# A change to a kernel

A Trainium2 kernel in raw Bass. Each change is traced through the code before it is run; then its result is given, and at the end why.

## The inputs

From the reference program:

~~~python
D_MODEL = 1024
BATCH = 1
SEQ = 512
DEPTH = 2
DEC_BATCH = 1
DEC_SEQ = 64
PAST_LEN = 256
CHUNK = 64
Q_BLOCK = 128
ROPE_THETA = 10000.0
NORM_EPS = 1e-6
NEG_INF = -1e30
A_HEADS = 8
A_D_NOPE = 64
A_D_ROPE = 32
A_D_QK = A_D_NOPE + A_D_ROPE
A_D_V = 64
A_D_CQ = 256
A_D_C = 128
A_COLS = A_D_CQ + A_D_C + A_D_ROPE
B_HEADS = 8
B_HD = 64
B_WIDTH = B_HEADS * B_HD
B_W_LORA = 64
B_A_LORA = 64
B_G_LORA = 128
B_PROJ = 3 * B_WIDTH + B_W_LORA + B_A_LORA + B_G_LORA
B_LN_EPS = 64e-5
C_HEADS = 8
C_KV_HEADS = 2
C_HD = 64
C_IDX_HEADS = 8
C_IDX_D = 64
C_TOPK = 256
C_COLS = C_HEADS * C_HD + 2 * C_KV_HEADS * C_HD + C_IDX_HEADS * C_IDX_D + C_IDX_D + C_IDX_HEADS
D_GROUPS = 4
D_WIDTH = 512
D_SPAN = 128
D_COLS = 2 * D_WIDTH
PEER_HEADS = 8
PEER_N_KEYS = 128
PEER_N_EXPERTS = PEER_N_KEYS * PEER_N_KEYS
PEER_DK = 128
PEER_TOPK = 16
PEER_BLOCK = 128
L0_IN = A_COLS + B_PROJ
L1_IN = C_COLS + D_COLS
L0_OUT_IN = A_HEADS * A_D_V + B_WIDTH
L1_OUT_IN = C_HEADS * C_HD + D_WIDTH
~~~

The reference program's inputs, by name, type and shape:

~~~text
x_prompt: float32 [1, 512, 1024]
x_sample: float32 [1, 64, 1024]
cache_a_ckv: float32 [1, 256, 128]
cache_a_krope: float32 [1, 256, 32]
state_b_wkv: float32 [1, 8, 64, 64]
state_b_shift: float32 [1, 1792]
cache_c_k: float32 [1, 256, 2, 64]
cache_c_v: float32 [1, 256, 2, 64]
cache_c_kidx: float32 [1, 256, 64]
l0_norm_mix: float32 [1024]
l0_w_in: float32 [1024, 2208]
a_q_norm: float32 [256]
a_w_uq: float32 [256, 768]
a_kv_norm: float32 [128]
a_w_ukv: float32 [128, 1024]
a_q_gain: float32 [96]
a_k_gain: float32 [96]
b_mu: float32 [1792]
b_w0: float32 [512]
b_w2: float32 [64, 512]
b_a0: float32 [512]
b_a2: float32 [64, 512]
b_g2: float32 [128, 512]
b_kk: float32 [512]
b_ka: float32 [512]
b_rk: float32 [8, 64]
b_ln_g: float32 [512]
b_ln_b: float32 [512]
l0_w_out: float32 [1024, 1024]
l0_norm_ffn: float32 [1024]
l0_peer_wq: float32 [1024, 1024]
l0_peer_keys: float32 [8, 2, 128, 64]
l0_peer_u: float32 [16384, 1024]
l0_peer_v: float32 [16384, 1024]
l1_norm_mix: float32 [1024]
l1_w_in: float32 [1024, 2376]
c_q_gain: float32 [64]
c_k_gain: float32 [64]
c_kidx_gain: float32 [64]
d_ln_g: float32 [512]
d_ln_b: float32 [512]
d_ws: float32 [4, 128, 128]
d_bs: float32 [4, 128]
l1_w_out: float32 [1024, 1024]
l1_norm_ffn: float32 [1024]
l1_peer_wq: float32 [1024, 1024]
l1_peer_keys: float32 [8, 2, 128, 64]
l1_peer_u: float32 [16384, 1024]
l1_peer_v: float32 [16384, 1024]
~~~

## The kernel

This version passes the check below. Parts that the changes do not touch are left out, as marked.

~~~python
from contextlib import ExitStack
import numpy as np
import concourse.bass as bass
from concourse import mybir
P = 128
F32 = mybir.dt.float32
U32 = mybir.dt.uint32
ALU = mybir.AluOpType
ACT = mybir.ActivationFunctionType
AX = mybir.AxisListType
D = 1024
KD = D // P
SEQ, DEC, PAST = 512, 64, 256
NT = 5
TOK = SEQ + DEC
PADT = NT * P
KT7 = 7
EPS = 1e-6
NEG = -1e30
AH, ANOPE, AROPE, AQK, AV = 8, 64, 32, 96, 64
ACQ, AC = 256, 128
ACOLS = ACQ + AC + AROPE
BH, BHD, BW = 8, 64, 512
BT = 14
# ... lines 25 to 31 left out
DW = 512
# ... lines 33 to 39 left out
class Signal:
    def __init__(self, handle):
        self.h, self.base = handle, 0
    def at(self, n):
        return self.base + n
    def end(self, n):
        self.base += n
class Chain:
    def __init__(self, eng, signal, base=0):
        self.eng, self.s, self.base, self.n = eng, signal, base, 0
# ... lines 50 to 52 left out
    def __call__(self, ins):
        ins.then_inc(self.s.h, 1)
        self.n += 1
        self.eng.wait_ge(self.s.h, self.s.at(self.base + self.n))
class Roots:
    half = None
    def __init__(self, sig):
        self.asked, self.done, self.n = sig("roots_asked"), sig("roots_done"), 0
    def send(self, ins):
        ins.then_inc(self.asked.h, 1)
        self.n += 1
        return self.n
    def get(self, dve, n=None):
        dve.wait_ge(self.done.h, self.done.at(n or self.n))
    def ask(self, dve, ins):
        self.send(ins)
        self.get(dve)
    def give(self, pool, i, ap):
        pool.wait_ge(self.asked.h, self.asked.at(i + 1))
        half = self.half[:, 0:1]
        half = half.broadcast_to(list(ap.shape)) if len(ap.shape) == 2 else half
        pool.tensor_tensor(ap, ap, half, ALU.pow).then_inc(self.done.h, 1)
    def end(self):
        self.asked.end(self.n), self.done.end(self.n)
class Room:
    def __init__(self, flat):
        self.flat, self.at = flat, 0
    def take(self, *shape):
        n = int(np.prod(shape))
        v = self.flat[:, self.at:self.at + n]
        self.at += n
        assert self.at <= self.flat.shape[1]
        if len(shape) == 1:
            return v
        names = "abcd"[:len(shape)]
        return v.rearrange(f"p ({' '.join(names)}) -> p {' '.join(names)}", **dict(zip(names[1:], shape[1:])))
OWN = 3 * (CCOLS + 2 * DW) + 4096 + D + 83
SIDE = OWN - 2 * NT * 512
def encoder(nc, io):
    ctx = ExitStack()
    with ctx:
        def sb(stack, name, shape, dt=F32):
            return stack.enter_context(nc.sbuf_tensor(name, shape, dt))
        names = {}
        def sig(name):
            if name not in names:
                names[name] = Signal(ctx.enter_context(nc.semaphore(name)))
            return names[name]
        pairs = [ctx.enter_context(nc.psum_tensor(f"banks{i}", [P, 1024], F32)) for i in range(4)]
        bank = [pairs[i // 2][:, 512 * (i % 2):512 * (i % 2) + 512] for i in range(8)]
        X = sb(ctx, "X", [P, NT, D])
        IDN = sb(ctx, "IDN", [P, 130])
        ident = IDN[:, 0:128]
        Roots.half = IDN[:, 128:129]
        own = sb(ctx, "own", [P, OWN])
        ring = sb(ctx, "ring", [P, RING, 2 * D])
        wide = ring[:, :, :].rearrange("p r n -> p (r n)")
        side = own[:, 0:SIDE]
        done = Room(own[:, SIDE:])
        OC, OBT = done.take(NT, 512), done.take(4, PADT)
        lo = ExitStack()
        CST = sb(lo, "CST", [P, 1408])
        BV = sb(lo, "BV", [P, V_MU + BT])
        MIX = sb(lo, "MIX", [P, BT + 4 + 40])
# ... lines 117 to 198 stand in the diff
                E = sb(st, f"E{tag}", [P, 3, 512])
                ET = sb(st, f"ET{tag}", [P, 2, 512])
                nmx = sb(st, f"nmx{tag}", [P, 3, 1])
                den = sb(st, f"den{tag}", [P, 3, 1])
                rden = sb(st, f"rden{tag}", [P, 2, 1])
                sc, so, mx, ex, tr, pt, rd, pv, fi = (sig(n) for n in (
                    "scores", "masked", "maxima", "exped", "probs_turned", "probs_copied", "sums_inverted",
                    "weighted", "heads_out"))
                every = (sc, so, mx, ex, tr, pt, rd, pv, fi)
                units = [(h, j) for h in range(AH) for j in range(NT)]
                N = len(units)
                with nc.Block() as block:
                    if prefetch:
                        @block.sync
                        def _(sp):
                            prefetch(sp)
                    @block.tensor
                    def _(pe):
# ... lines 217 to 223 left out
                        def turn(u):
# ... lines 225 to 228 left out
                            for k in range(QT_KEYS[j]):
                                mm = pe.transpose(bank[3 + u % 2][:, k * P:(k + 1) * P],
                                                  E[:, u % 3, k * P:(k + 1) * P], ident)
                            mm.then_inc(tr.h, 1)
                        def weigh(u):
# ... lines 234 to 237 left out
                            for k in range(QT_KEYS[j]):
                                mm = pe.matmul(bank[5 + u % 2][:, 0:64], ET[:, u % 2, k * P:(k + 1) * P],
                                               V_of(h // 4, h, QT_FIRST[j] + k),
                                               start=(k == 0), stop=(k == QT_KEYS[j] - 1))
                            mm.then_inc(pv.h, 1)
# ... lines 243 to 252 left out
                    def _(dve):
                        def soft(u):
                            h, j = units[u]
                            n, s = QT_KEYS[j] * P, u % 3
                            dve.wait_ge(sc.h, sc.at(u + 1))
                            if u >= 3:
                                dve.wait_ge(ex.h, ex.at(u - 2))
                            dve.scalar_tensor_tensor(S[:, s, 0:n], bank[u % 3][:, 0:n], scale, SEL[:, j, 0:n],
                                                     ALU.mult, ALU.add).then_inc(so.h, 1)
                            dve.wait_ge(so.h, so.at(u + 1))
                            dve.tensor_reduce(nmx[:, s, :], S[:, s, 0:n], AX.X, ALU.max, negate=True).then_inc(mx.h, 1)
                        def finish(u):
                            h, j = units[u]
                            dve.wait_ge(ex.h, ex.at(u + 1))
                            dve.reciprocal(rden[:, u % 2, :], den[:, u % 3, :]).then_inc(rd.h, 1)
                            dve.wait_ge(rd.h, rd.at(u + 1))
                            dve.wait_ge(pv.h, pv.at(u + 1))
                            dve.tensor_scalar(OUT[:, j, h * 64:h * 64 + 64], bank[5 + u % 2][:, 0:64],
                                              rden[:, u % 2, :], None, ALU.mult).then_inc(fi.h, 1)
                        soft(0)
                        soft(1)
                        for u in range(N):
                            if u + 2 < N:
                                soft(u + 2)
                            if u >= 1:
                                finish(u - 1)
                        finish(N - 1)
                    @block.scalar
                    def _(act):
                        def expo(u):
                            h, j = units[u]
                            n, s = QT_KEYS[j] * P, u % 3
                            act.wait_ge(mx.h, mx.at(u + 1))
                            if u >= 3:
                                act.wait_ge(tr.h, tr.at(u - 2))
                                act.wait_ge(rd.h, rd.at(u - 2))
                            act.activation(E[:, s, 0:n], S[:, s, 0:n], ACT.Exp, bias=nmx[:, s, :],
                                           accum_out=den[:, s, :]).then_inc(ex.h, 1)
                        def copy(u):
                            h, j = units[u]
                            n = QT_KEYS[j] * P
                            act.wait_ge(tr.h, tr.at(u + 1))
                            if u >= 2:
                                act.wait_ge(pv.h, pv.at(u - 1))
                            act.activation(ET[:, u % 2, 0:n], bank[3 + u % 2][:, 0:n], ACT.Copy).then_inc(pt.h, 1)
                        expo(0)
                        for u in range(N):
                            if u + 1 < N:
                                expo(u + 1)
                            copy(u)
                for s in every:
                    s.end(N)
        SH = sb(lo, "SH", [P, 3, BT])
        l0 = ExitStack()
        PA = sb(l0, "PA", [P, NT, ACOLS])
        PB = sb(l0, "PB", [P, BT, TOK])
        big, by = Room(wide), Room(side)
# ... lines 310 to 316 stand in the diff
                  prefetch=lambda sp: sp.dma_start(CST[:, :], io["cst"]).then_inc(sig("constants_loaded").h, 16))
        rwkv(nc, io, sb, sig, bank, CST, BV, MIX, IDN, wide, side, PA, PB, OBT, X)
        l0.close()
        lo.close()
# ... lines 321 to 327 stand in the diff
        if t % 2:
            order.append(("b", n))
            n += 1
    order += [("lift", 0), ("b", n), ("lift", 1)]
    n += 1
    for u in range(NU):
        while n < min(2 * BT, 7 + 2 * u):
            order.append(("b", n))
            n += 1
        order.append(("turn", u))
        if u + 2 < NU:
            order.append(("lift", u + 2))
    order += [("b", i) for i in range(n, 2 * BT)]
    return order
HALF = TOK // 2
UNITS = [("q", t, [0, 1, 2, 3, 6][t]) for t in range(NT)] + [("k", k, k) for k in range(KT7)]
# ... lines 344 to 356 stand in the diff
    WA = at_start.take(KD, ACOLS)
    spare = Room(OBT.rearrange("p f n -> p (f n)"))
    in_x = Room(X[:, :, :].rearrange("p t d -> p (t d)"))
# ... lines 360 to 373 stand in the diff
    small, lifts_in = sig("small_loaded"), sig("lift_weights_loaded")
    bv, om, sh = sig("vectors_loaded"), sig("mix_ready"), sig("shifted")
# ... lines 376 to 394 stand in the diff
        "lifted", "lifted_copied", "rotated", "heads_turned", "heads_copied"))
    roots = Roots(sig)
    order = front_order()
    slab_of = {f: i for i, (a, n) in enumerate(SLABS) for f in range(a, a + n)}
    def after(i):
        f, n = SLABS[i]
        return NT + 2 * (f + n)
# ... lines 402 to 407 stand in the diff
            sp.wait_ge(mm_.h, mm_.at(after(0)))
            sp.dma_start(MSK, io["mask"]).then_inc(ml.h, 16)
            for i in range(4, len(SLABS)):
                prior = max(j for j in range(i) if HOMES[j] == HOMES[i])
                sp.wait_ge(mm_.h, mm_.at(after(prior)))
                slab(sp, i)
                if i == 4:
                    sp.wait_ge(cn.h, cn.at(2 * NT))
                    for t in range(4):
                        r = slice(t * P, (t + 1) * P)
                        sp.dma_start(io["out_a_ckv_p"][0, r, :], PA[:, t, ACQ:ACQ + AC]).then_inc(stored.h, 16)
                        sp.dma_start(io["out_a_krope_p"][0, r, :], PA[:, t, ACQ + AC:]).then_inc(stored.h, 16)
                    sp.dma_start(io["out_a_ckv_s"][0], PA[0:DEC, 4, ACQ:ACQ + AC]).then_inc(stored.h, 16)
                    sp.dma_start(io["out_a_krope_s"][0], PA[0:DEC, 4, ACQ + AC:]).then_inc(stored.h, 16)
            sp.wait_ge(border.h, border.at(16 + BT))
            sp.dma_start(io["out_b_shift_p"], SH[:, 1, :]).then_inc(stored.h, 16)
            sp.dma_start(io["out_b_shift_s"], SH[:, 2, :]).then_inc(stored.h, 16)
            sp.wait_ge(ml.h, ml.at(16))
            sp.wait_ge(stored.h, stored.at(192))
# ... lines 427 to 435 stand in the diff
                        m = pe.matmul(bank[i % 2][:, 0:ACOLS], XT[:, k, i * P:(i + 1) * P], WA[:, k, :],
                                      start=(k == 0), stop=(k == KD - 1))
                    m.then_inc(mm_.h, 1)
                elif what == "b":
                    f, half = i // 2, i % 2
                    s = slab_of[f]
                    first = SLABS[s][0]
# ... lines 443 to 445 left out
                    pe.wait_ge(ev.h, ev.at(NT + i - 1))
# ... lines 447 to 451 left out
                elif what == "turn_in":
# ... lines 453 to 457 left out
                    m.then_inc(tr.h, 1)
                elif what == "lift":
                    kind, t, kt = UNITS[i]
                    if i == 0:
                        pe.wait_ge(lat.h, lat.at(2 * NT))
                        pe.wait_ge(lifts_in.h, lifts_in.at(32))
                        pe.wait_ge(small.h, small.at(48))
                    else:
                        pe.wait_ge(cp.h, cp.at(i))
                    for b in range(2):
                        dst = bank[2 + b]
# ... lines 469 to 472 left out
                        else:
                            m = pe.matmul(dst[:, :], LT[:, t * P:(t + 1) * P], wukv[:, b * 512:(b + 1) * 512],
                                          start=True, stop=True)
                    m.then_inc(up.h, 1)
                else:
                    pe.wait_ge(ro.h, ro.at(i + 1))
                    if i >= 2:
                        pe.wait_ge(e2.h, e2.at(2 * (i - 1)))
                    for h in range(AH):
                        m = pe.transpose(bank[4 + 2 * (i % 2) + h // 4][0:AQK, (h % 4) * P:(h % 4 + 1) * P],
                                         Y[:, i % 3, h, :], ident)
# ... lines 484 to 495 stand in the diff
                                       accum_out=ss[:, j, i:i + 1]).then_inc(sq.h, 1)
                elif what == "b":
                    f, b = i // 2, bank[(NT + i) % 2]
                    raw, half = RAW[:, f % 2, :], slice(HALF * (i % 2), HALF * (i % 2) + HALF)
                    if i == 0:
                        act.wait_ge(om.h, om.at(1))
                    act.wait_ge(mm_.h, mm_.at(NT + i + 1))
# ... lines 503 to 509 left out
                    act.activation(PB[:, f, half], b[:, 0:HALF], ACT.Copy, scale=omu[:, f:f + 1]).then_inc(ev.h, 1)
                elif what == "turn_in":
                    act.wait_ge(tr.h, tr.at(i + 1))
# ... lines 513 to 516 left out
                    act.activation(LT[:, kt * P:(kt + 1) * P], b[:, 256:384], ACT.Copy).then_inc(lat.h, 1)
                elif what == "lift":
# ... lines 519 to 522 left out
                    for b in range(2):
# ... lines 524 to 527 left out
                        else:
                            s4 = src[:, :].rearrange("p (h n) -> p h n", h=4)
                            act.activation(y[:, :, 0:ANOPE], s4[:, :, 0:ANOPE], ACT.Copy)
                            ins = act.activation(V[:, t, 4 * b:4 * b + 4, :], s4[:, :, ANOPE:], ACT.Copy)
                    ins.then_inc(cp.h, 1)
                else:
                    kind, t, kt = UNITS[i]
                    act.wait_ge(t2.h, t2.at(i + 1))
                    dst = QT if kind == "q" else KT
                    for b in range(2):
                        act.activation(dst[0:AQK, 4 * b:4 * b + 4, t * P:(t + 1) * P],
                                       bank[4 + 2 * (i % 2) + b][0:AQK, :].rearrange("p (h n) -> p h n", h=4),
                                       ACT.Copy).then_inc(e2.h, 1)
# ... lines 541 to 547 stand in the diff
            ch(dve.memset(SEL, 0.0))
            for h in range(2):
                dve.memset(SEL[64 * h:64 * h + 64, h::10], 1.0)
            def shift(f):
                raw, mu = RAW[:, f % 2, :], BV[:, V_MU + f:V_MU + f + 1]
                if f == 0:
                    dve.wait_ge(border.h, border.at(16))
                dve.wait_ge(ev.h, ev.at(NT + 2 * f + 2))
                ch.add(dve.tensor_copy(raw[:, SEQ + 1:SEQ + 2], SH[:, 0, f:f + 1]))
                ch(dve.scalar_tensor_tensor(PB[:, f, 0:SEQ], raw[:, 0:SEQ], mu, PB[:, f, 0:SEQ], ALU.mult, ALU.add))
                ch(dve.scalar_tensor_tensor(PB[:, f, SEQ:], raw[:, SEQ + 1:TOK + 1], mu, PB[:, f, SEQ:], ALU.mult,
                                            ALU.add))
                dve.tensor_copy(SH[:, 1:3, f], raw[:, SEQ::TOK + 1 - SEQ]).then_inc(border.h, 1)
                dve.wait_ge(border.h, border.at(16 + f + 1))
                dve.engine_nop().then_inc(sh.h, 1)
            dve.wait_ge(gl.h, gl.at(64))
            dve.wait_ge(sq.h, sq.at(2 * NT))
# ... lines 565 to 571 left out
            def squares(u):
# ... lines 573 to 583 left out
            asked = []
            dve.wait_ge(small.h, small.at(48))
# ... lines 586 to 592 left out
            for u, (kind, t, kt) in enumerate(UNITS):
                if u + 1 < NU:
                    squares(u + 1)
                y = Y[:, u % 3, :, :]
                roots.get(dve, asked[u])
                ch(dve.tensor_tensor(y, y, hs[:, u % 2, :].unsqueeze(2).broadcast_to([P, AH, AQK]), ALU.mult))
                ch(dve.tensor_tensor(y, y, gains[:, int(kind == "k"), :].unsqueeze(1).broadcast_to([P, AH, AQK]), ALU.mult))
                rotate(dve, ch, y[:, :, ANOPE:], RT[:, kt, :], RC, RS, AH, 16, ro)
                while nf < BT and ready[nf] < turned[u]:
                    shift(nf)
                    nf += 1
            for f in range(nf, BT):
                shift(f)
# ... lines 606 to 611 stand in the diff
                roots.give(pool, 2 + u, hs[:, u % 2, :])
    for i, s in enumerate(wl):
        s.end(16 * HOMES.count(i))
    wa.end(16), gl.end(64), ml.end(16), small.end(48), lifts_in.end(32), border.end(16 + BT), stored.end(192)
    mm_.end(NT + 2 * BT), ev.end(NT + 2 * BT), sq.end(2 * NT), cn.end(2 * NT), tr.end(NT), lat.end(2 * NT)
    roots.end()
    up.end(NU), cp.end(NU), ro.end(NU), t2.end(NU), e2.end(2 * NU)
    bv.end(16), om.end(1), sh.end(BT)
def square_heads(dve, ch, y, sq, hs):
    ch(dve.tensor_tensor(sq, y, y, ALU.mult))
# ... lines 622 to 639 left out
def rwkv(nc, io, sb, sig, bank, CST, BV, MIX, IDN, wide, side, PA, PB, OBT, X):
    ident, eps = IDN[:, 0:128], IDN[:, 129:130]
# ... lines 642 to 645 left out
    loaded, stored, dve_chain = sig("loaded"), sig("stored"), sig("dve_chain")
    st = ExitStack()
    big, by = Room(wide), Room(side)
# ... lines 649 to 655 left out
    with ExitStack() as s2:
# ... lines 657 to 671 left out
        KF, RF, VF = 4, 0, 8
# ... lines 673 to 682 left out
        with nc.Block() as block:
            @block.sync
            def _(sp):
                sp.wait_ge(zc.h, zc.at(1))
                for dst, src in ((W2A[0:64, 0, :], io["b_w2"]), (W2A[64:P, 1, :], io["b_a2"]), (G2[:, :], io["b_g2"])):
                    sp.dma_start(dst, src).then_inc(loaded.h, 16)
                sp.wait_ge(loaded.h, loaded.at(48))
            @block.gpsimd
            def _(pool):
                pool.memset(W2A[:, :, :], 0.0).then_inc(zc.h, 1)
                pool.memset(VB[:, :, :], 0.0)
                pool.memset(V8[:, :, :], 0.0).then_inc(zc.h, 1)
                pool.memset(AR[:, :, :, :, :], 0.0).then_inc(zc.h, 1)
                pool.memset(BB[:, :, :, :], 0.0).then_inc(zc.h, 1)
                pool.memset(KB[:, :, :, :], 0.0).then_inc(zc.h, 1)
            @block.vector
            def _(dve):
# ... lines 700 to 719 left out
                for p in range(4):
                    R, K, V = slots[RF + p], slots[KF + p], slots[VF + p]
# ... lines 722 to 747 left out
                    dve.tensor_tensor(OBT[:, p, 0:512], bank[5][:, :], V[:, 0:512], ALU.mult).then_inc(d5.h, 1)
                    dve.wait_ge(dve_chain.h, dve_chain.at(ch.n))
# ... lines 750 to 752 left out
                dve.tensor_tensor(OBT[:, :, 512:TOK], bank[7][:, 0:256].rearrange("p (q n) -> p q n", q=4),
                                  PB[:, VF:VF + 4, 512:], ALU.mult).then_inc(d5.h, 1)
                dve.wait_ge(dve_chain.h, dve_chain.at(ch.n))
                dve_chain.end(ch.n)
            @block.scalar
            def _(act):
                def lora_out(p):
# ... lines 760 to 762 left out
                    for i, (dst, col) in enumerate(((T0S[p % 2], V_W0), (T3S[p % 2], V_A0))):
                        act.activation(dst[:, 0:512], bank[i][:, :], ACT.Sigmoid, bias=BV[:, col + p:col + p + 1])
                        act.activation(dst[:, 512:], bank[3][:, 64 * i:64 * i + 64], ACT.Sigmoid,
                                       bias=BV[:, col + p:col + p + 1]).then_inc(zg.h, 1)
# ... lines 767 to 780 left out
                def keys(p):
                    if p >= 2:
                        act.wait_ge(pd.h, pd.at(p - 1))
                    act.activation(KNS[p % 2], slots[KF + p], ACT.Copy,
                                   scale=BV[:, V_KK + p:V_KK + p + 1]).then_inc(kt.h, 1)
                    act.wait_ge(zg.h, zg.at(3 * p + 2))
                    act.activation(T2S[p % 2], T3S[p % 2], ACT.Identity, bias=oka[:, p:p + 1],
                                   scale=BV[:, V_KA + p:V_KA + p + 1]).then_inc(kt.h, 1)
# ... lines 789 to 792 left out
                for p in range(4):
                    if p >= 2:
                        act.wait_ge(sp1.h, sp1.at(p - 1))
                    act.activation(KNS[p % 2], slots[KF + p], ACT.Square,
                                   scale=BV[:, V_KK + p:V_KK + p + 1]).then_inc(d2.h, 1)
# ... lines 798 to 802 left out
                for p in range(4):
# ... lines 804 to 815 left out
                    if p == 2:
                        for h in range(2):
                            q = slice(64 * h, 64 * h + 64)
                            act.activation(V8[q, :, 64 * h:64 * h + 64], PB[q, VF:VF + 4, 512:], ACT.Copy).then_inc(v8.h, 1)
# ... lines 820 to 824 left out
            def _(pe):
# ... lines 826 to 845 left out
                pe.wait_ge(loaded.h, loaded.at(48))
# ... lines 847 to 885 left out
    with ExitStack() as s2:
# ... lines 887 to 921 left out
        roots = Roots(sig)
# ... lines 923 to 931 left out
        def pe_stage(pe, c, k):
# ... lines 933 to 970 left out
            elif k == 13:
                if c:
                    pe.wait_ge(st_sig.h, st_sig.at(c))
                if c == last:
                    pe.wait_ge(loaded.h, loaded.at(16))
# ... lines 976 to 1076 left out
        with nc.Block() as block:
            @block.sync
            def _(sp):
                sp.wait_ge(st_sig.h, st_sig.at(last))
                sp.dma_start(io["out_b_wkv_p"], ST[:, :, :]).then_inc(stored.h, 16)
                sp.wait_ge(made[(last - 1) % LANES].h,
                           made[(last - 1) % LANES].at(count(last - 1, 15) + 1))
                sp.wait_ge(stored.h, stored.at(16))
                sp.dma_start(ST[:, :, :], io["wkv_t"]).then_inc(loaded.h, 16)
                wv = io["l0_w_out"].rearrange("(k p) n -> p k n", p=P)
                for i in (1, 0):
                    k = slice(4 * i, 4 * i + 4)
                    sp.dma_start(first_out[:, k, :], wv[:, k, :]).then_inc(wl[i].h, 16)
                sp.wait_ge(st_sig.h, st_sig.at(NCH))
                sp.dma_start(io["out_b_wkv_s"], ST[:, :, :]).then_inc(stored.h, 16)
                sp.wait_ge(stored.h, stored.at(32))
            @block.tensor
            def _(pe):
                pe.wait_ge(zs.h, zs.at(2))
                for c, k in turns:
                    pe_stage(pe, c, k)
            @block.scalar
            def _(act):
                for c, k in turns:
                    act_stage(act, c, k)
            @block.gpsimd
            def _(pool):
                for c in range(NCH):
                    roots.give(pool, c, ys[:, 1, :])
            @block.vector
            def _(dve):
                ch = Chain(dve, dve_chain)
                dve.memset(ST[:, :, :], 0.0).then_inc(zs.h, 1)
                dve.memset(OBT[:, :, TOK:PADT], 0.0)
                dve.memset(YB, 0.0).then_inc(zs.h, 1)
                dve.wait_ge(zs.h, zs.at(2))
                for c, k in turns:
                    if (c, k) == (last, 15):
                        dve.wait_ge(loaded.h, loaded.at(16))
                    dve_stage(dve, ch, c, k)
                dve_chain.end(ch.n)
# ... lines 1118 to 1144 left out
class Experts:
    def __init__(self, io, sig, bank, ident, X, XN, QP, KB, ring, take):
        self.io, self.bank, self.ident = io, bank, ident
        self.X, self.XN, self.QP, self.KB, self.ring = X, XN, QP, KB, ring
# ... lines 1149 to 1184 left out
    def act_exp(self, act, g):
        act.wait_ge(self.best.h, g + 1)
        act.activation(self.GX, self.BS, ACT.Exp, bias=self.NM, accum_out=self.GS[:, 0:1]).then_inc(self.exped.h, 1)
# ... lines 1188 to 1275 left out
    def dve_dot(self, dve, s):
# ... lines 1277 to 1281 left out
        dve.scalar_tensor_tensor(u, u, 1.0, self.XN[:, of_slot(s)[1], :], ALU.mult, ALU.mult,
                                 accum_out=self.HD[:, g % 2, k:k + 1]).then_inc(self.dots.h, 1)
# ... lines 1284 to 1337 left out
class Banks:
# ... lines 1339 to 1353 left out
    def get(self, eng, at):
        eng.wait_ge(self.written[at[0]].h, at[1])
        return self.tile[at[0]]
    def spent(self, eng, at):
        eng.wait_ge(self.emptied[at[0]].h, at[1])
# ... lines 1359 to 1364 left out
class Layer1:
    def __init__(self, io, sig, banks, ident, X, XN, QP, experts, own, keep, tiles, base, plan, before):
        self.io, self.banks, self.ident, self.X, self.XN, self.QP, self.ex = io, banks, ident, X, XN, QP, experts
        self.tiles, self.before, self.nt = tiles, before, len(tiles)
        self.sample = self.nt - 1 if 4 in tiles else None
        self.KT, self.IKT, self.VV, self.WT, self.DB, self.RT, self.gn = keep
# ... lines 1371 to 1373 left out
        big = max(self.n)
        at = [0]
# ... lines 1376 to 1386 left out
        at[0] = 3 * (CCOLS + 2 * DW)
        self.W = [cut(own, 2048, [2048]) for _ in range(2)]
        self.GM = cut(own, D, [D])
        self.IW, self.hs, self.ms, self.ss = cut(own, 24, [3, 8]), cut(own, 33, [3, 11]), cut(own, 6, [3, 2]), cut(own, 6, [2, 3])
# ... lines 1391 to 1393 left out
        self.QT = qv.rearrange("p (i h n) -> p i h n", i=2, h=8)
# ... lines 1395 to 1402 left out
        xn = XN[:, f0:f0 + 2, :].rearrange("p t n -> p (t n)")
# ... lines 1404 to 1435 left out
    def plan(self, base, scale, c, prep, heads, gap, top, att, pace, norm2, out, o, query, q, ln):
# ... lines 1437 to 1515 left out
        self.end = self.todo["act"][-1][0]
# ... lines 1517 to 1519 left out
        self.at = {}
        for x in self.todo["pe"]:
            kind, key = x[1], x[2:]
            place = key[:-1] if kind in ("in", "out", "query") else key
# ... lines 1524 to 1527 left out
    def slab_end(self, eng, s):
        if s % 2 == 0:
            eng.wait_ge(self.hs_.h, self.hs_.at(s // 2 + 1))
# ... lines 1531 to 1536 left out
    def slab(self, pe, s):
        sl = (self.sl0, self.sl1)[s % 2]
        pe.wait_ge(sl.h, sl.at(16 * (s // 2 + 1)))
        a, b = COLUMNS[s // 2] if s < NC + ND else (0, 512)
        return self.W[s % 2][:, 0:HK * (b - a)].rearrange("p (k n) -> p k n", k=HK)
    def sp(self, sp):
        io, nt, b = self.io, self.nt, self.banks
# ... lines 1544 to 1555 left out
        sp.dma_start(self.GM, io["l1_norm_mix"].partition_broadcast(P)).then_inc(self.gl.h, 16)
# ... lines 1557 to 1560 left out
        sp.dma_start(self.lg, io["d_ln_g"].partition_broadcast(P)).then_inc(self.ll.h, 16)
        sp.dma_start(self.lb, io["d_ln_b"].partition_broadcast(P)).then_inc(self.ll.h, 16)
# ... lines 1563 to 1566 left out
        if self.sample is not None:
            self.slab_end(sp, NC + ND - 1)
            kvw = io["cache_c_v"][0].rearrange("(k p) h n -> p k (h n)", p=P)
            for dst, src in ((self.KTs[:, :, 0:2 * P], io["ck_t"]), (self.IKTs[:, 0:2 * P], io["kidx_t"]),
                             (self.VVs[:, 0:2, :, :].rearrange("p k h n -> p k (h n)"), kvw)):
                sp.dma_start(dst, src).then_inc(self.cl.h, 16)
        for i, t in enumerate(self.tiles):
            sp.wait_ge(self.hd.h, self.hd.at(i + 1))
            n = DEC if t == 4 else P
            for name, f, l in (("c_k", 512, 640), ("c_v", 640, 768), ("c_kidx", 1280, 1344)):
# ... lines 1577 to 1579 left out
                sp.dma_start(o[t % 4 * P:t % 4 * P + n, :], self.PC[0:n, i, f:l]).then_inc(self.st.h, 16)
        if self.sample is not None:
            sp.wait_ge(self.vn.h, self.vn.at(nt))
            sp.dma_start(io["out_d_v_s"][0], self.OD[0:DEC, self.sample, DW:]).then_inc(self.st.h, 16)
# ... lines 1584 to 1587 left out
        sp.dma_start(self.GM, io["l1_norm_ffn"].partition_broadcast(P)).then_inc(self.gl.h, 16)
        sp.wait_ge(self.st.h, self.st.at(self.stores()))
        for s in range(NC + ND + 2, NC + ND + NO + NQ):
            load(s)
            if self.sample is not None and s == NC + ND + NO + 1:
                for half in range(2):
                    b.spent(sp, self.at["turn", 1, self.sample, half])
                sp.dma_start(self.XN[DEC:P, 4, :], self.XN[0:DEC, 4, :]).then_inc(self.xd.h, 16)
    def stores(self):
        return 16 * (3 * self.nt + (self.sample is not None))
    def sp_wait(self, eng):
        eng.wait_ge(self.st.h, self.st.at(self.stores()))
    def pe(self, pe, kind, *key):
        b, ident, nt = self.banks, self.ident, self.nt
# ... lines 1602 to 1607 left out
        if kind == "turn":
            w, i, half = key
            pe.wait_ge(self.xn.h, self.xn.at(w * nt + i + 1))
# ... lines 1611 to 1688 left out
    def act(self, act, kind, *key):
        b, nt = self.banks, self.nt
        if kind == "square":
# ... lines 1692 to 1697 left out
            act.activation(self.XN[:, t, :], self.X[:, t, :], ACT.Square,
                           accum_out=self.ss[:, w, i:i + 1]).then_inc(self.sq.h, 1)
        elif kind == "xt":
            w, i, half = key
            src = b.get(act, self.at["turn", w, i, half]).rearrange("p (k n) -> p k n", k=4)
            if w == 0:
                dst = self.QP[:, self.tiles[i], 4 * half:4 * half + 4, :]
            else:
                act.wait_ge(self.st.h, self.st.at(self.stores()))
                dst = self.XQ[:, 4 * half:4 * half + 4, i * P:(i + 1) * P]
# ... lines 1708 to 1742 left out
        elif kind == "exp":
# ... lines 1744 to 1749 left out
            act.activation(self.E[:, u % 2, 0:n], self.S[:, u % 2, 0:n], ACT.Exp, bias=self.nmx[:, u % 2:u % 2 + 1],
                           accum_out=self.den[:, u % 2:u % 2 + 1]).then_inc(self.ex_.h, 1)
# ... lines 1752 to 1776 left out
    def pool(self, pool, kind, *key):
        half = lambda ap: self.half.broadcast_to(list(ap.shape))
        if kind == "root":
# ... lines 1780 to 1782 left out
            pool.tensor_tensor(x, x, self.half, ALU.pow).then_inc(self.rt.h, 1)
# ... lines 1784 to 1840 left out
    def settle(self, dve, ch, i):
        v, mean, var = self.OD[:, i, DW:], self.ms[:, i, 0:1], self.ms[:, i, 1:2]
# ... lines 1843 to 1955 left out
class Layer0:
    def __init__(self, io, sig, banks, ident, X, XN, QP, experts, side, late, OC, OBT, plan):
        self.io, self.banks, self.ident, self.X, self.XN, self.QP, self.ex = io, banks, ident, X, XN, QP, experts
        self.OC, self.OBT, self.before = OC, OBT, None
        room = Room(side)
        self.W = [room.take(HK, 512) for _ in range(2)]
        self.GM, self.ss = room.take(D), room.take(NT)
# ... lines 1963 to 1971 left out
        self.sq, self.mn, self.rt, self.xn, self.sl0, self.sl1, self.hs_, self.xd, self.qz = (span(n) for n in counts)
        self.plan(**plan)
    def plan(self, out, o, norm, step, query, q):
# ... lines 1975 to 2006 left out
        self.at = {}
        for x in self.todo["pe"]:
            kind, key = x[1], x[2:]
            place = key[:-1] if kind in ("out", "query") else key
# ... lines 2011 to 2017 left out
    def slab(self, pe, s):
        sl = (self.sl0, self.sl1)[s % 2]
        pe.wait_ge(sl.h, sl.at(16 * (s // 2 + 1)))
        return self.W[s % 2]
# ... lines 2022 to 2036 left out
    def pe(self, pe, kind, *key):
        b, ident = self.banks, self.ident
# ... lines 2039 to 2074 left out
    def act(self, act, kind, *key):
# ... lines 2076 to 2081 left out
        elif kind == "square":
# ... lines 2083 to 2085 left out
            act.activation(self.XN[:, REST[i], :], self.X[:, REST[i], :], ACT.Square,
                           accum_out=self.ss[:, i:i + 1]).then_inc(self.sq.h, 1)
# ... lines 2088 to 2137 left out
def tail(nc, io, sb, sig, bank, ident, half, X, own, ring, OC, OBT):
    st = ExitStack()
    XN = sb(st, "XN", [P, NT, D])
    QP = sb(st, "QP", [P, NT, PH, P])
# ... lines 2142 to 2146 left out
    wo, wq, gl = [sig(f"weights_loaded{i}") for i in range(2)], sig("weights_loaded2"), sig("gains_loaded")
    xl, tr, ot, mm_, ad, sq, mn, rt, xn, xt, qm, ev = (sig(n) for n in (
# ... lines 2149 to 2151 left out
    stored, xz = sig("outputs_stored"), sig("x_zeroed")
    k0 = keep[:, :]
    KT = k0[:, 0:1024].rearrange("p (a n) -> p a n", a=2)
# ... lines 2155 to 2158 left out
    RT = k0[:, 2564:2884].rearrange("p (t n) -> p t n", t=NT)
    gn = k0[:, 2884:3076].rearrange("p (g n) -> p g n", g=3)
    named = [0]
    def take(shape, dt=F32):
        named[0] += 1
        v = sb(st, f"route{named[0]}", [P] + shape, dt)
        return v[tuple(slice(None) for _ in range(len(shape) + 1))]
# ... lines 2166 to 2170 left out
    for tiles, base, plan in ((SETS[0], 324, PLAN_A), (SETS[1], 580, PLAN_B)):
# ... lines 2172 to 2180 left out
    with nc.Block() as block:
        @block.sync
        def _(sp):
# ... lines 2184 to 2218 left out
        def _(pool):
            pool.memset(KB[:, :, :], 0.0).then_inc(kz.h, 1)
            pool.iota(ex.IOT, [[1, PK]], base=0, channel_multiplier=0,
                      allow_small_or_imprecise_dtypes=True).then_inc(kz.h, 1)
            pool.wait_ge(mn.h, mn.at(1))
            pool.tensor_tensor(ss0, ss0, half, ALU.pow).then_inc(rt.h, 1)
            pool.wait_ge(ol.h, ol.at(160))
            pool.affine_select(out=WT, in_=WT, compare_op=ALU.is_ge, fill=0.0, base=0,
                               pattern=[[0, 4], [1, P]], channel_multiplier=-1).then_inc(wm.h, 1)
            beside = Beside(mixers, "pool")
            for s in range(S_ALL):
                if s == 0:
                    pool.wait_ge(mm_.h, mm_.at(2))
                if s == RING // 2:
                    pool.wait_ge(qm.h, qm.at(PH))
                ex.pool_gather(pool, s)
                for m, x in beside.until(s - RING + PRE):
                    m.pool(pool, *x)
        @block.tensor
        def _(pe):
# ... lines 2239 to 2293 left out
        def _(act):
# ... lines 2295 to 2326 left out
        def _(dve):
# ... lines 2328 to 2392 left out
def _constants():
# ... lines 2394 to 2402 left out
    idn = np.concatenate([np.eye(P), np.full((P, 1), -0.5), np.full((P, 1), 1e-12)], axis=1).astype(np.float32)
# ... lines 2404 to 2436 left out
    arrays, io = {}, {}
# ... lines 2438 to 2440 left out
        io[name] = nc.dram_tensor(f"in_{name}", v.shape, mybir.dt.from_np(v.dtype), kind="ExternalInput").ap()
# ... lines 2442 to 2446 left out
    for name, _ in _OUTS:
# ... lines 2448 to 2454 left out
~~~

## The check

Each version is built for the chip and then run in the instruction-level simulator with its race detector on. The run must end, and the outputs must be finite and agree with the reference within bounds. A version can fail by a data race, a semaphore race, a deadlock, NaN or inf, wrong values, a read of memory that it has not written, or a refusal by the build. The simulator fills memory that was never written with NaN and refuses most reads of bytes that still belong to an earlier tile.

## Change 1, to the kernel above

~~~diff
--- before.py
+++ after.py
@@ -117,82 +117,6 @@
         dve_chain = sig("dve_chain")
         loaded = sig("loaded")
         stored = sig("stored")
-        def load_x(eng):
-            for t in range(4):
-                eng.dma_start(X[:, t, :], io["x_prompt"][0, t * P:(t + 1) * P, :]).then_inc(loaded.h, 16)
-            eng.dma_start(X[0:DEC, 4, :], io["x_sample"][0]).then_inc(loaded.h, 16)
-        def norm(stack, tag, gain, src_load, XN, XT, more_loads=None, place=None):
-            with ExitStack() as st:
-                gB = place(D) if place else sb(st, f"gB{tag}", [P, D])
-                junk = place(D) if place else sb(st, f"junk{tag}", [P, D])
-                ss = sb(st, f"ss{tag}", [P, 8])
-                xz, sq, xn, tr, ev = (sig(n) for n in ("x_zeroed", "squares", "normed", "transposed", "evacuated"))
-                nload = [0]
-                roots = Roots(sig)
-                with nc.Block() as block:
-                    @block.sync
-                    def _(sp):
-                        sp.dma_start(gB[:, 0:D], gain.partition_broadcast(P)).then_inc(loaded.h, 16)
-                        nload[0] += 1
-                        if src_load:
-                            load_x(sp)
-                            nload[0] += 5
-                            sp.dma_start(IDN[:, :], io["idn"]).then_inc(loaded.h, 16)
-                            nload[0] += 1
-                        if more_loads:
-                            more_loads(sp)
-                    @block.scalar
-                    def _(act):
-                        act.wait_ge(loaded.h, loaded.at(16 * nload[0]))
-                        if src_load:
-                            act.wait_ge(xz.h, xz.at(1))
-                        for t in range(NT):
-                            act.activation(junk[:, :], X[:, t, :], ACT.Square,
-                                           accum_out=ss[:, t:t + 1]).then_inc(sq.h, 1)
-                            act.wait_ge(sq.h, sq.base + t + 1)
-                        for t in range(NT):
-                            for b in range(2):
-                                act.wait_ge(tr.h, tr.at(2 * t + b + 1))
-                                act.activation(XT[:, 4 * b:4 * b + 4, t * P:(t + 1) * P],
-                                               bank[(2 * t + b) % 4][:, :].rearrange("p (k n) -> p k n", k=4),
-                                               ACT.Copy).then_inc(ev.h, 1)
-                    @block.vector
-                    def _(dve):
-                        if src_load:
-                            dve.memset(X[DEC:P, 4, :], 0.0).then_inc(xz.h, 1)
-                        dve.wait_ge(loaded.h, loaded.at(16 * nload[0]))
-                        asked = []
-                        def mean(t):
-                            dve.wait_ge(sq.h, sq.at(t + 1))
-                            asked.append(roots.send(dve.tensor_scalar(ss[:, t:t + 1], ss[:, t:t + 1], 1.0 / D, EPS,
-                                                                      ALU.mult, ALU.add)))
-                        mean(0)
-                        for t in range(NT):
-                            if t + 1 < NT:
-                                mean(t + 1)
-                            roots.get(dve, asked[t])
-                            dve.scalar_tensor_tensor(XN[:, t, :], X[:, t, :], ss[:, t:t + 1], gB[:, :],
-                                                     ALU.mult, ALU.mult).then_inc(xn.h, 1)
-                    @block.gpsimd
-                    def _(pool):
-                        for t in range(NT):
-                            roots.give(pool, t, ss[:, t:t + 1])
-                    @block.tensor
-                    def _(pe):
-                        for t in range(NT):
-                            pe.wait_ge(xn.h, xn.at(t + 1))
-                            for b in range(2):
-                                if t >= 2:
-                                    pe.wait_ge(ev.h, ev.at(2 * (t - 2) + b + 1))
-                                for k in range(4):
-                                    mm = pe.transpose(bank[(2 * t + b) % 4][:, k * P:(k + 1) * P],
-                                                      XN[:, t, (4 * b + k) * P:(4 * b + k + 1) * P], ident)
-                                mm.then_inc(tr.h, 1)
-                loaded.end(16 * nload[0])
-                if src_load:
-                    xz.end(1)
-                roots.end()
-                sq.end(NT), xn.end(NT), tr.end(2 * NT), ev.end(2 * NT)
         def attention(tag, rows, QT, key_of, V_of, SEL, scale, OUT, prefetch=None):
             with ExitStack() as st:
                 S = sb(st, f"S{tag}", [P, 3, 512])
@@ -310,7 +234,7 @@
         QT, KT = big.take(AH, PADT), big.take(AH, KT7 * P)
         V = by.take(KT7, AH, AV)
         with ExitStack() as st:
-            front(nc, io, sb, sig, st, bank, ident, BV, MIX, CST, X, PA, PB, SH, OBT, big, by, QT, KT, V, norm)
+            front(nc, io, sb, sig, st, bank, IDN, BV, MIX, CST, X, PA, PB, SH, OBT, big, by, QT, KT, V)
         MSK = side[:, V_END:V_END + NT * 512].rearrange("p (t n) -> p t n", t=NT)
         attention("A", AQK, QT, lambda a, h, c, n: KT[0:AQK, h, c:c + n], lambda a, h, k: V[:, k, h, :],
                   MSK, float(AQK) ** -0.5, OC,
@@ -321,7 +245,8 @@
         tail(nc, io, sb, sig, bank, ident, IDN[:, 128:129], X, own, ring, OC, OBT)
 V_END = KT7 * AH * AV
 def front_order():
-    order = [("a", t) for t in range(NT)] + [("b", n) for n in range(3)]
+    order = [("x", 0), ("x", 1), ("a", 0), ("x", 2), ("a", 1), ("x", 3), ("a", 2), ("x", 4), ("a", 3), ("a", 4)]
+    order += [("b", n) for n in range(3)]
     n = 3
     for t in range(NT):
         order.append(("turn_in", t))
@@ -344,13 +269,14 @@
 NU = len(UNITS)
 SLABS = [(0, 3), (3, 2), (5, 2), (7, 1), (8, 2), (10, 2), (12, 1), (13, 1)]
 HOMES = [0, 1, 2, 3, 1, 2, 3, 1]
-def front(nc, io, sb, sig, st, bank, ident, BV, MIX, CST, X, PA, PB, SH, OBT, big, by, QT, KT, V, norm):
-    loaded, stored, dve_chain = sig("loaded"), sig("stored"), sig("dve_chain")
+def front(nc, io, sb, sig, st, bank, IDN, BV, MIX, CST, X, PA, PB, SH, OBT, big, by, QT, KT, V):
+    stored, dve_chain = sig("stored"), sig("dve_chain")
+    ident = IDN[:, 0:128]
     XT = sb(st, "XT", [P, KD, PADT])
     LT = sb(st, "LT", [P, KT7 * P])
     KRC = sb(st, "KRC", [P, 2, AROPE])
     RT = sb(st, "RT", [P, KT7, 32])
-    ss = sb(st, "ssA", [P, 2, NT])
+    ss, sx = sb(st, "ssA", [P, 2, NT]), sb(st, "ssX", [P, NT])
     SQ = sb(st, "SQ", [P, AH, AQK])
     hs = sb(st, "hs", [P, 2, AH])
     at_start = Room(QT.rearrange("p h n -> p (h n)"))
@@ -360,14 +286,14 @@
     W = [by.take(KD, 3 * P), big.take(KD, 2 * P), big.take(KD, 2 * P), spare.take(KD, P)]
     CQT, gains = spare.take(2, PADT), spare.take(2, AQK)
     gq, gc = by.take(ACQ), by.take(AC)
-    Y, wuq, wukv, junk = (in_x.take(3, AH, AQK), in_x.take(2, AH * AQK), in_x.take(AH * (ANOPE + AV)),
-                          in_x.take(ACQ))
+    Y, wuq, wukv = in_x.take(3, AH, AQK), in_x.take(2, AH * AQK), in_x.take(AH * (ANOPE + AV))
     both = SQ[:, :, :].rearrange("p h n -> p (h n)")
     RC, RS = (both[:, 256 * i:256 * i + 256].rearrange("p (h a n) -> p h a n", h=AH, a=2) for i in range(2))
     MSK = W[0].rearrange("p k n -> p (k n)")[:, 0:NT * 512].rearrange("p (t n) -> p t n", t=NT)
     omu, oka, SEL = MIX[:, 0:BT], MIX[:, BT:BT + 4], MIX[:, BT + 4:]
     RAW = CST[:, 0:2 * (TOK + 2)].rearrange("p (b n) -> p b n", b=2)
-    edge = Room(PB[:, :, :].rearrange("p f n -> p (f n)"))
+    edge = Room(PB[:, 10:, :].rearrange("p f n -> p (f n)"))
+    gain, junk = edge.take(D), edge.take(D)
     wv = io["l0_w_in"].rearrange("(k p) n -> p k n", p=P)
     wa, wl = sig("a_weights_loaded"), [sig(f"weights_loaded{i}") for i in range(4)]
     gl, ml, border = sig("gains_loaded"), sig("masks_loaded"), sig("borders")
@@ -376,19 +302,10 @@
     def slab(sp, i):
         f, n = SLABS[i]
         sp.dma_start(W[HOMES[i]][:, :, 0:n * P], wv[:, :, ACOLS + f * P:ACOLS + (f + n) * P]).then_inc(wl[HOMES[i]].h, 16)
-    def early(sp):
-        sp.dma_start(BV[:, :], io["bvec"]).then_inc(sig("vectors_loaded").h, 16)
-        sp.dma_start(WA, wv[:, :, 0:ACOLS]).then_inc(wa.h, 16)
-        for i in range(4):
-            slab(sp, i)
-        for dst, src in ((gq, io["a_q_norm"].partition_broadcast(P)), (gc, io["a_kv_norm"].partition_broadcast(P)),
-                         (gains[:, 0, :], io["a_q_gain"].partition_broadcast(P)),
-                         (gains[:, 1, :], io["a_k_gain"].partition_broadcast(P))):
-            sp.dma_start(dst, src).then_inc(gl.h, 16)
-        for dst, src in ((RT[:, :, :], io["rope_a"]), (LT[:, 4 * P:6 * P], io["ckv_t"]),
-                         (KRC[:, :, :], io["cache_a_krope"][0].rearrange("(k p) n -> p k n", p=P))):
-            sp.dma_start(dst, src).then_inc(small.h, 16)
-    norm(st, "a", io["l0_norm_mix"], True, X, XT, early, place=edge.take)
+    xl = [sig(f"x_loaded{i}") for i in range(3)]
+    xz, sx_, xm, xr, xn, xt, xc = (sig(n) for n in (
+        "x_zeroed", "x_squares", "x_means", "x_roots", "x_normed", "x_turned", "x_copied"))
+    X_OF = [(0, 64), (1, 16), (2, 16), (2, 32), (2, 48)]
     mm_, ev = sig("products"), sig("evacuated")
     sq, cn, tr, lat = sig("squares"), sig("normed"), sig("transposed"), sig("latents_copied")
     up, cp, ro, t2, e2 = (sig(n) for n in (
@@ -402,6 +319,30 @@
     with nc.Block() as block:
         @block.sync
         def _(sp):
+            def x_tile(t, s):
+                sp.dma_start(X[:, t, :], io["x_prompt"][0, t * P:(t + 1) * P, :]).then_inc(s.h, 16)
+            x_tile(0, xl[0])
+            sp.dma_start(gain, io["l0_norm_mix"].partition_broadcast(P)).then_inc(xl[0].h, 16)
+            sp.dma_start(IDN[:, :], io["idn"]).then_inc(xl[0].h, 16)
+            sp.dma_start(BV[:, :], io["bvec"]).then_inc(bv.h, 16)
+            x_tile(1, xl[1])
+            x_tile(2, xl[2])
+            sp.wait_ge(xl[2].h, xl[2].at(16))
+            x_tile(3, xl[2])
+            sp.dma_start(WA, wv[:, :, 0:ACOLS]).then_inc(wa.h, 16)
+            sp.wait_ge(xl[2].h, xl[2].at(32))
+            sp.wait_ge(xz.h, xz.at(1))
+            sp.dma_start(X[0:DEC, 4, :], io["x_sample"][0]).then_inc(xl[2].h, 16)
+            for i in range(4):
+                slab(sp, i)
+            for dst, src in ((gq, io["a_q_norm"].partition_broadcast(P)), (gc, io["a_kv_norm"].partition_broadcast(P)),
+                             (gains[:, 0, :], io["a_q_gain"].partition_broadcast(P)),
+                             (gains[:, 1, :], io["a_k_gain"].partition_broadcast(P))):
+                sp.dma_start(dst, src).then_inc(gl.h, 16)
+            for dst, src in ((RT[:, :, :], io["rope_a"]), (LT[:, 4 * P:6 * P], io["ckv_t"]),
+                             (KRC[:, :, :], io["cache_a_krope"][0].rearrange("(k p) n -> p k n", p=P))):
+                sp.dma_start(dst, src).then_inc(small.h, 16)
+            sp.wait_ge(xt.h, xt.at(2 * NT))
             sp.dma_start(wuq, io["a_w_uq"].rearrange("(k p) n -> p k n", p=P)).then_inc(lifts_in.h, 16)
             sp.dma_start(wukv, io["a_w_ukv"]).then_inc(lifts_in.h, 16)
             sp.dma_start(SH[:, 0, :], io["shift_t"]).then_inc(border.h, 16)
@@ -427,9 +368,19 @@
         @block.tensor
         def _(pe):
             for what, i in order:
-                if what == "a":
+                if what == "x":
+                    pe.wait_ge(xn.h, xn.at(i + 1))
+                    for b in range(2):
+                        if i >= 2:
+                            pe.wait_ge(xc.h, xc.at(2 * (i - 2) + b + 1))
+                        for k in range(4):
+                            m = pe.transpose(bank[4 + (2 * i + b) % 4][:, k * P:(k + 1) * P],
+                                             X[:, i, (4 * b + k) * P:(4 * b + k + 1) * P], ident)
+                        m.then_inc(xt.h, 1)
+                elif what == "a":
                     if i == 0:
                         pe.wait_ge(wa.h, wa.at(16))
+                    pe.wait_ge(xc.h, xc.at(2 * i + 2))
                     if i >= 2:
                         pe.wait_ge(ev.h, ev.at(i - 1))
                     for k in range(KD):
@@ -484,12 +435,31 @@
                     m.then_inc(t2.h, 1)
         @block.scalar
         def _(act):
+            def x_square(t):
+                s, n = X_OF[t]
+                act.wait_ge(xl[s].h, xl[s].at(n))
+                if t == 0:
+                    act.wait_ge(xl[0].h, xl[0].at(48))
+                else:
+                    act.wait_ge(sx_.h, sx_.at(t))
+                act.activation(junk, X[:, t, :], ACT.Square, accum_out=sx[:, t:t + 1]).then_inc(sx_.h, 1)
+            x_square(0)
+            x_square(1)
             for what, i in order:
-                if what == "a":
+                if what == "x":
+                    for b in range(2):
+                        act.wait_ge(xt.h, xt.at(2 * i + b + 1))
+                        act.activation(XT[:, 4 * b:4 * b + 4, i * P:(i + 1) * P],
+                                       bank[4 + (2 * i + b) % 4][:, :].rearrange("p (k n) -> p k n", k=4),
+                                       ACT.Copy).then_inc(xc.h, 1)
+                    if i + 2 < NT:
+                        x_square(i + 2)
+                elif what == "a":
                     act.wait_ge(mm_.h, mm_.at(i + 1))
                     act.activation(PA[:, i, :], bank[i % 2][:, 0:ACOLS], ACT.Copy).then_inc(ev.h, 1)
                     act.wait_ge(ev.h, ev.at(i + 1))
                     for j, (a, b) in enumerate(((0, ACQ), (ACQ, ACQ + AC))):
+                        act.wait_ge(sx_.h, sx_.at(min(i + 3, NT)))
                         if i or j:
                             act.wait_ge(sq.h, sq.at(2 * i + j))
                         act.activation(junk[:, 0:b - a], PA[:, i, a:b], ACT.Square,
@@ -541,7 +511,19 @@
         @block.vector
         def _(dve):
             ch = Chain(dve, dve_chain)
+            dve.memset(X[DEC:P, 4, :], 0.0).then_inc(xz.h, 1)
             dve.memset(RAW[:, :, 0:1], 0.0)
+            def x_mean(t):
+                dve.wait_ge(sx_.h, sx_.at(t + 1))
+                dve.tensor_scalar(sx[:, t:t + 1], sx[:, t:t + 1], 1.0 / D, EPS, ALU.mult, ALU.add).then_inc(xm.h, 1)
+            dve.wait_ge(xl[0].h, xl[0].at(48))
+            x_mean(0)
+            for t in range(NT):
+                if t + 1 < NT:
+                    x_mean(t + 1)
+                dve.wait_ge(xr.h, xr.at(t + 1))
+                dve.scalar_tensor_tensor(X[:, t, :], X[:, t, :], sx[:, t:t + 1], gain, ALU.mult,
+                                         ALU.mult).then_inc(xn.h, 1)
             dve.wait_ge(bv.h, bv.at(16))
             dve.tensor_scalar(omu, BV[:, V_MU:V_MU + BT], -1.0, 1.0, ALU.mult, ALU.add).then_inc(om.h, 1)
             dve.tensor_scalar(oka, BV[:, V_KA:V_KA + 4], -1.0, 1.0, ALU.mult, ALU.add)
@@ -606,6 +588,10 @@
             dve_chain.end(ch.n)
         @block.gpsimd
         def _(pool):
+            pool.wait_ge(xl[0].h, xl[0].at(48))
+            for t in range(NT):
+                pool.wait_ge(xm.h, xm.at(t + 1))
+                pool.tensor_tensor(sx[:, t:t + 1], sx[:, t:t + 1], IDN[:, 128:129], ALU.pow).then_inc(xr.h, 1)
             for i in range(2):
                 roots.give(pool, i, ss[:, i, :])
             for u in range(NU):
~~~

### Trace

1. The diff, in order.
 - The `norm` and `load_x` helpers go, with their block and their uses of `loaded`, `x_zeroed`, `squares`, `normed`, `transposed`, `evacuated`.
 - The call `front(...)` passes `IDN` and drops `norm`.
 - `front_order` interleaves `("x", t)` with `("a", t)`.
 - `front` gets `sx`. `gain` and `junk` are cut from `PB[:, 10:, :]`, and `junk` leaves `in_x`.
 - New signals are `x_loaded0..2`, `x_squares`, `x_means`, `x_roots`, `x_normed`, `x_turned`, `x_copied`. The table `X_OF` is new, and `x_zeroed` is reused.
 - The sync queue loads X, gain, IDN, BV, WA, the slabs and the small tensors, then waits `xt` at 10 before `wuq`.
 - PE gains the "x" branch on banks 4 to 7 and an `xc` wait in "a".
 - ACT gains `x_square`, the "x" copies and an `sx_` wait in "a".
 - DVE gains the pad memset, `x_mean` and the in-place scaling of X.
 - Pool gains five `pow` operations.

2. Space and constants. `PB[:, 10:, :]` holds 4 * 576 = 2304 elements, and `gain` plus `junk` take 2048, so the cut fits. `sx` adds 20 bytes per partition, which is small. The assertion in `Room.take` closes this.

3. Order on PE and ACT. The order is x0 x1 a0 x2 a1 x3 a2 x4 a3 a4. Could the transposes overwrite a bank still being copied? Tile 0 uses banks 4 and 5, tile 1 uses 6 and 7, and tile 2 returns to 4 and 5 after `pe.wait_ge(xc.h, xc.at(2 * (i - 2) + b + 1))`, which is 1 and then 2. Tile 4 waits for 5 and 6, the copies of tile 2. The "a" products use banks 0 and 1. "a" i waits `xc` at 2i + 2, both copies of its own tile. These banks are safe within the x phase.

4. X loads on the sync queue. Tile 0, `gain` and IDN each add 16 to `xl[0]`. BV adds to `bv`. Tile 1 adds 16 to `xl[1]`. Tile 2 adds 16 to `xl[2]`, and the queue waits for 16 before tile 3, then for 32 before the sample tile. Partial completions of two DMAs therefore cannot mix at 16 or 32 on `xl[2]`. Final values are `xl[0]` = 48, `xl[1]` = 16, `xl[2]` = 48. The Trainium skill's DMA page says a DMA posts 16 in total, whichever engines it uses, so these totals are exact.

5. First trip of ACT. The program starts with `x_square(0)`. It runs `s, n = X_OF[t]` and then `act.wait_ge(xl[s].h, xl[s].at(n))`. The table is `X_OF = [(0, 64), (1, 16), (2, 16), (2, 32), (2, 48)]`, so for t = 0 the wait is `xl[0] >= 64`. The question is whether a fourth DMA adds to `xl[0]`. The increments on it are `x_tile(0, xl[0])`, the `gain` load and the `IDN` load, each `.then_inc(xl[0].h, 16)`. The next line, for BV, increments `bv.h`. Tiles 1, 2 and 3 go to `xl[1]` and `xl[2]`, and the sample tile goes to `xl[2]`.

6. Could the base or an earlier user supply 16 more? `x_loaded0` is created in this function by `sig(f"x_loaded{i}")`, `Signal` starts with base 0, and `front` is the first block that runs. `xl` as a Python name is local to `front`, and the next line of the same function waits for `xl[0].at(48)`, as do DVE and Pool, matching three loads. The value stays at 48 for ever. The wait for 64 is never met.

7. Consequence of that wait. ACT issues no square, so `sx_` stays 0. DVE passes `xl[0]` at 48 and stops in `x_mean(0)` at `dve.wait_ge(sx_.h, sx_.at(1))`. Pool stops at `xm` 1. PE stops at `xn` 1 for `("x", 0)`. The sync queue issues its loads and stops at `xt` 10. Nothing else can wake ACT, so every engine stands still.

8. With that wait set aside, does the rest of the chain close? DVE at t = 1 needs `sx_` 3, which ACT issues after the x0 copies, and those need only `xn` 1. At t = 3 it needs `sx_` 5, issued after the x2 copies, which need `xn` 3. No further cycle appears here.

9. `junk` on ACT. Before a0, four x squares are issued, since `x_square(3)` follows x1, while the wait is `min(0 + 3, 5)` = 3. The wait `ev` 1 on the later PA copy covers the fourth, because the ACT queue is strict FIFO. In the other direction, `x_square(4)` comes after a0 and waits `xl[2]` 48 and `sx_` 4. The j = 1 square of a0, which writes `junk[:, 0:128]`, has no wait on its `sq` value 2 before `x_square(4)` rewrites those bytes. This is a possible same-engine write-after-write report, but it lies behind the wait of step 5.

10. In-place X. ACT reads tile t for the square, DVE scales it after `x_mean(t)` has waited for `sx_` t + 1, and PE reads it after `xn` t + 1. `wuq` and `wukv` overwrite X after `xt` 10. Pad rows 64 to 127 of tile 4 are written by the DVE memset, ACT reads them after `xl[2]` 48, which follows the `xz` wait, and DVE scales them after `x_mean(4)` has waited for ACT's `sx_` 5. These accesses are ordered.

11. `x_zeroed`. The old `norm` ended with `xz.end(1)`; no added line ends it, and the printed ending of `front` lacks it. `tail` takes the same signal by `sig("x_zeroed")`, with base 0 and value 1. A wait there for `at(1)` would be met early. Its waits are among the lines left out, and `tail` is far beyond the first stop.

12. Weighing. The wait of ACT for 64 on a semaphore that can reach only 48 is certain on every schedule and is the first instruction ACT meets. The unguarded `junk` rewrite and the stale `x_zeroed` are only possible faults, and both need ACT to have passed that wait. The forecast is a hang at the very start of the front block.

Verdict before the run: it deadlocks (chance of passing: 2 in 100).

### Result

The version deadlocked.

~~~text
DeadlockException: Deadlock detected!
simulate(): machine quiescent with 61 timeline(s) still parked — deadlock:
  core 0 I-108: parked on SemWait { wait: SyncWait { sync_type: semaphore, id: 123, ant_name: Some("x_normed"), wait_mode: sem_ge_imm, wait_value: Some(1), wait_reg: None }, receive_overhead_ns: 29 }
  core 0 I-1385: parked on SemWait { wait: SyncWait 
~~~

## Trying a fix

Step 5 found this: the message shows `x_normed` parked at 1, behind ACT's first wait for 64 in `X_OF`; the message is cut there. The entry must be 48, all three loads. The faults named in steps 9 and 11 are mended too, with the other new signals' missing ends.

~~~diff
--- before.py
+++ after.py
@@ -306,5 +306,5 @@
     xz, sx_, xm, xr, xn, xt, xc = (sig(n) for n in (
         "x_zeroed", "x_squares", "x_means", "x_roots", "x_normed", "x_turned", "x_copied"))
-    X_OF = [(0, 64), (1, 16), (2, 16), (2, 32), (2, 48)]
+    X_OF = [(0, 48), (1, 16), (2, 16), (2, 32), (2, 48)]
     mm_, ev = sig("products"), sig("evacuated")
     sq, cn, tr, lat = sig("squares"), sig("normed"), sig("transposed"), sig("latents_copied")
@@ -443,4 +443,6 @@
                 else:
                     act.wait_ge(sx_.h, sx_.at(t))
+                if t == 4:
+                    act.wait_ge(sq.h, sq.at(2))
                 act.activation(junk, X[:, t, :], ACT.Square, accum_out=sx[:, t:t + 1]).then_inc(sx_.h, 1)
             x_square(0)
@@ -604,4 +606,6 @@
     up.end(NU), cp.end(NU), ro.end(NU), t2.end(NU), e2.end(2 * NU)
     bv.end(16), om.end(1), sh.end(BT)
+    xl[0].end(48), xl[1].end(16), xl[2].end(48), xz.end(1)
+    sx_.end(NT), xm.end(NT), xr.end(NT), xn.end(NT), xt.end(2 * NT), xc.end(2 * NT)
 def square_heads(dve, ch, y, sq, hs):
     ch(dve.tensor_tensor(sq, y, y, ALU.mult))
~~~

The wait for 48 is met by three loads. `x_square(4)` follows both squares of a0 in ACT order, so `sq` 2 is reachable there and orders the `junk` rewrite. The ends match the increments, so any reuse of those names in `tail` through `at` starts from the right base. The remaining risk lies in left-out lines: a bank or a piece of `PB` used earlier than assumed, or a raw count on a shared name. Chance of passing: 84 in 100.

The patched version passed the check.

The run confirms that 48 on `x_loaded0` can be met and that the front block ends; the patched version was not run on a chip. The patch cures the fault and keeps the interleaved order. The wait for `sq` 2 orders `x_square(4)` after the second square of a0. That wait and the added ends were not tested alone. The repeated `xl[0].at(48)` in `x_square` is now redundant.

## Why change 1 failed

The deciding rule comes from the code: a wait must not exceed the sum of the increments on its semaphore. The Trainium skill's DMA page supplies the 16 that each DMA brings.

Before the change, `nload[0]` was raised beside the loads of `norm`, and ACT waited for `loaded.at(16 * nload[0])`. The awaited value therefore followed the count.

A chip would hang at the same wait, by that arithmetic (not run).

The trace in hindsight. The forecast of the trace was right. Steps 5 and 6 decided it, and both hold. Step 7 named the PE wait that the message prints.

The first run settled the main wait only, since ACT never reached the `junk` overlap of step 9. The patched version orders that rewrite before it is reached, so no run shows whether the overlap alone would fail.

The stale `x_zeroed` of step 11 rested on left-out waits in `tail`. The patched version ends that signal.

To carry over. When a change regroups DMAs over several semaphores and keeps the wait values in a table, add up 16 for each DMA on each semaphore and compare the sum with every table entry, the first one included.
